# A change to a kernel

A Trainium2 kernel in raw Bass. Each change is traced through the code before it is run; then its result is given, and at the end why.

## The inputs

From the reference program:

~~~python
D_MODEL = 1024
BATCH = 1
SEQ = 2048
DEPTH = 1
DEC_BATCH = 8
DEC_SEQ = 4
PAST_LEN = 16384
PAGE_SIZE = 128
MIX_W = D_MODEL
H_GLA = 4
DV_GLA = MIX_W // 2 // H_GLA
DK_GLA = DV_GLA // 2
GLA_RANK = 16
GLA_TAU = 16.0
H_GDN = 4
DK_GDN = MIX_W // 2 // H_GDN
DV_GDN = DK_GDN
GDN_CONV_W = 4
D_FF = ((8 * D_MODEL // 3) + 127) // 128 * 128
FFN_CONV_W = 3
CHUNK = 32
EPS = 1e-6
GLA_QK = H_GLA * DK_GLA
GLA_V = H_GLA * DV_GLA
GDN_QK = H_GDN * DK_GDN
GDN_V = H_GDN * DV_GDN
GDN_CONV_C = 2 * GDN_QK + GDN_V
IN_SIZES = [GLA_QK, GLA_QK, GLA_V, GLA_V, GLA_RANK, GDN_CONV_C, GDN_V, H_GDN, H_GDN]
N_IN = sum(IN_SIZES)
IN_IDX = list(np.cumsum(IN_SIZES)[:-1].tolist())
kernel_name = "hymba_gla_gdn_convffn_step"
_drawn_inputs = setup_inputs
def setup_inputs(seed: int = 0) -> dict:
    key = jax.random.key(seed)
    ks = jax.random.split(key, 24)
    nrm = jax.random.normal
    f32 = jnp.float32
    dt_min, dt_max = 0.001, 0.1
    dt0 = jnp.exp(jax.random.uniform(ks[13], (DEPTH, H_GDN), f32) * (np.log(dt_max) - np.log(dt_min)) + np.log(dt_min))
    return {
        "x_prompt": nrm(ks[0], (BATCH, SEQ, D_MODEL), f32),
        "x_sample": nrm(ks[1], (DEC_BATCH, DEC_SEQ, D_MODEL), f32),
        "state_gla": 0.3 * nrm(ks[2], (DEPTH, DEC_BATCH, H_GLA, DK_GLA, DV_GLA), f32),
        "state_gdn": 0.1 * nrm(ks[3], (DEPTH, DEC_BATCH, H_GDN, DK_GDN, DV_GDN), f32),
        "state_gdn_conv": nrm(ks[4], (DEPTH, DEC_BATCH, GDN_CONV_W - 1, GDN_CONV_C), f32),
        "state_ffn_conv": nrm(ks[5], (DEPTH, DEC_BATCH, FFN_CONV_W - 1, 2 * D_FF), f32),
        "norm1_g": 1.0 + 0.02 * nrm(ks[6], (DEPTH, D_MODEL), f32),
        "w_in": nrm(ks[7], (DEPTH, D_MODEL, N_IN), f32) * D_MODEL ** -0.5,
        "gla_w_a2": nrm(ks[8], (DEPTH, GLA_RANK, GLA_QK), f32) * GLA_RANK ** -0.5,
        "gla_b_a": 0.1 * nrm(ks[9], (DEPTH, GLA_QK), f32),
        "gla_norm_g": 1.0 + 0.02 * nrm(ks[10], (DEPTH, DV_GLA), f32),
        "gdn_conv_w": nrm(ks[11], (DEPTH, GDN_CONV_W, GDN_CONV_C), f32) * GDN_CONV_W ** -0.5,
        "gdn_a_log": jnp.log(jax.random.uniform(ks[12], (DEPTH, H_GDN), f32, 1.0, 16.0)),
        "gdn_dt_bias": dt0 + jnp.log(-jnp.expm1(-dt0)),
        "gdn_norm_g": 1.0 + 0.02 * nrm(ks[14], (DEPTH, DV_GDN), f32),
        "w_out": nrm(ks[15], (DEPTH, MIX_W, D_MODEL), f32) * MIX_W ** -0.5,
        "norm2_g": 1.0 + 0.02 * nrm(ks[16], (DEPTH, D_MODEL), f32),
        "w_up": nrm(ks[17], (DEPTH, D_MODEL, 2 * D_FF), f32) * D_MODEL ** -0.5,
        "ffn_conv_w": nrm(ks[18], (DEPTH, FFN_CONV_W, 2 * D_FF), f32) * FFN_CONV_W ** -0.5,
        "w_down": nrm(ks[19], (DEPTH, D_FF, D_MODEL), f32) * D_FF ** -0.5,
        "norm_f_g": 1.0 + 0.02 * nrm(ks[20], (D_MODEL,), f32),
    }
def setup_inputs(seed=0):
    import zlib
    import numpy as np
    out = dict(_drawn_inputs(seed))
    spreads = {}
    factors = {'gla_norm_g': 6.229, 'gdn_norm_g': 7.196, 'norm2_g': 2.864, 'norm_f_g': 2.95}
    for name, (base, spread) in spreads.items():
        noise = np.random.default_rng([zlib.crc32(name.encode()), seed]).standard_normal(out[name].shape)
        drawn = base * np.exp(spread * noise) if base else spread * noise
        out[name] = __import__('jax').numpy.asarray(drawn.astype(out[name].dtype))
    for name, factor in factors.items():
        out[name] = (out[name] * factor).astype(out[name].dtype)
    return out
~~~

## The kernel

This version passes the check below. Parts that the changes do not touch are left out, as marked.

~~~python
# ... lines 1 to 6 stand in the diff
I32 = mybir.dt.int32
ALU = mybir.AluOpType
ACT = mybir.ActivationFunctionType
AX_X = mybir.AxisListType.X
D = 1024
T = 2048
NB, TS = 8, 4
S = NB * TS
# ... lines 15 to 17 left out
H = 4
# ... lines 19 to 25 left out
GW = NIN // GROUPS
O_QA, O_VA, O_GA, O_LOW, O_QKV, O_Z, O_BETA, O_DEC = 0, 512, 1024, 1536, 1552, 3088, 3600, 3604
EPS = 1e-6
ABS_BITS = 0x7FFFFFFF
SPANS = [64, 32, 16, 8, 4, 2, 1]
NL = len(SPANS)
SAMPLE_LEVELS = [NL - 2, NL - 1]
# ... lines 33 to 39 stand in the diff
UB = 5
UW = ALL // UB
YT = TILES + 1
A_MQ_GLA, A_MK_GDN, A_TAPS, A_WU, A_X = 9216, 10240, 10752, 11588, 14080
# ... lines 44 to 51 left out
def mixers(nc, arena, s_states_out, x_prompt, x_sample, x_t, state_gla, state_gdn, state_conv, norm1_g, w_in, w_a2, b_a,
           gla_g, conv_w, a_log, dt_bias, gdn_g, w_out, norm2_g, resid, hn_t,
           gla_p, gdn_p, conv_p, gla_s, gdn_s, conv_s, w_up, ffn_taps):
    with ExitStack() as ctx:
        def sb(name, shape, dt=F32):
            return ctx.enter_context(nc.sbuf_tensor(name, shape, dt))
        bank = [ctx.enter_context(nc.psum_tensor(f"mixer_bank{i}", [C, 512], F32)) for i in range(8)]
        w = arena[:, :].rearrange("p (k n) -> p k n", k=KT)
        ident = sb("ident", [C, C])
        ones = sb("ones", [C, C])
        level = sb("level", [C, NL, C])
# ... lines 63 to 93 left out
        qka = sb("qka", [C, 4, C])
# ... lines 95 to 98 left out
        ke = ex
        qe = sb("qe", [C, NL, 2, C])
# ... lines 101 to 104 left out
        at = sb("at", [C, 2, 2, C])
# ... lines 106 to 125 left out
        xi, xit = (shared(qe_, i) for i in range(2))
        pp = (shared(qe_, 2), shared(ex_, 2))
# ... lines 128 to 153 left out
        def sem(name):
            taken.append(ctx.enter_context(nc.semaphore(name)))
            return taken[-1]
# ... lines 157 to 199 left out
        s_qe_made = sem("qe_made")
        s_at_done = sem("at_done")
        s_at_level = sem("at_level")
# ... lines 203 to 229 left out
        s_qk_done = sem("qk_done")
        s_ab_made = sem("ab_made")
        s_ltm_made = sem("ltm_made")
        s_pp_cleared = sem("pp_cleared")
# ... lines 234 to 239 stand in the diff
        s_og_done = sem("og_done")
        s_sg_done = sem("sg_done")
        s_sg_new = sem("sg_new")
        s_wt_done = sem("wt_done")
# ... lines 244 to 283 left out
        s_held = sem("held")
        block = ctx.enter_context(nc.Block())
        def heads(b):
            return bank[b][:, :].rearrange("p (h i) -> p h i", h=H)
        def ring(g):
            return 1 if g == 0 else g % 2
        def blocks(v, l, r):
            span = SPANS[l]
            if len(v.shape) == 2:
                return v.rearrange("p (b r i) -> p b r i", r=2, i=span)[:, :, r, :]
            return v.rearrange("p g (b r i) -> p g b r i", r=2, i=span)[:, :, :, r, :]
# ... lines 295 to 300 stand in the diff
        def _(sp):
            x_columns = x_t.rearrange("(k p) n -> p k n", p=C)
            sp.dma_start(xc[:, :, :], x_columns[:, :, 0:C]).then_inc(s_xc_loaded, 16)
            sp.dma_start(xt[:, :], x_prompt[0:C, :]).then_inc(s_x_loaded, 16)
            def w_group(g):
                cols = slice(g * GW, (g + 1) * GW)
                sp.dma_start(w[:, :, cols], w_in.rearrange("(k p) n -> p k n", p=C)[:, :, cols])\
# ... lines 308 to 319 left out
            for p in range(3):
                cols = slice(p * 512, p * 512 + 512)
                sp.dma_start(taps[p][0:4, :], conv_w[:, cols]).then_inc(s_taps_loaded, 16)
                sp.dma_start(taps[p][4:28, :], state_conv[:, cols]).then_inc(s_taps_loaded, 16)
# ... lines 324 to 329 left out
            def wo_chunks(j, last):
                for i in range(4, last):
                    sp.wait_ge(s_wo_used, 16 * j + i - 3)
                    wo_chunk(j, i)
            def out_stores(t, rows, columns, n, reload):
# ... lines 335 to 339 left out
                sp.sem_inc(s_held, 1)
# ... lines 341 to 353 left out
            with sp.Fori(1, TILES - 2) as t:
                before = sp.snap(t - 1)
# ... lines 356 to 359 left out
                sp.sem_inc(s_held, 1)
# ... lines 361 to 401 left out
            for g in range(2):
                for half, part, slot in X_PARTS:
                    c0 = 2 * N0 * g + N0 * part
# ... lines 405 to 429 left out
        def _(gp):
            gp.memset(ident[:, :], 0.0).then_inc(s_ident_made, 1)
# ... lines 432 to 444 left out
            for l, span in enumerate(SPANS):
                v = level[:, l, :].rearrange("p (b r i) -> p b r i", r=2, i=span)[:, :, 1, :]
# ... lines 447 to 449 left out
            def within(v, pattern, row, length, low):
                steps = pattern if low else [[-p, n] for p, n in pattern]
                return gp.affine_select(out=v, in_=v, compare_op=ALU.is_ge, fill=0.0,
                                        base=0 if low else length - 1, pattern=steps,
                                        channel_multiplier=row if low else -row)
            for low in (True, False):
# ... lines 456 to 458 left out
                for l, span in enumerate(SPANS):
                    v = level[:, l, :].rearrange("p (b r i) -> p b r i", r=2, i=span)[:, :, 1, :]
                    x = within(v, [[-2 * span, C // (2 * span)], [0, span]], 1, span, low)
# ... lines 462 to 464 left out
            gp.tensor_tensor(incl_s[:, :], ident[0:S, 0:S], level[0:S, la_, 0:S], ALU.add)\
# ... lines 466 to 471 left out
            def mixer(t, n, sample, out):
                N = S if sample else C
                levels = SAMPLE_LEVELS if sample else range(NL)
# ... lines 475 to 477 left out
                gp.sem_inc(s_held, 1)
# ... lines 479 to 484 left out
                gp.tensor_tensor(ug[0:N, :, 0:N], m[0:N, 0:N].unsqueeze(1).to_broadcast([N, H, N]),
                                 gg[0:N, :].unsqueeze(2).to_broadcast([N, H, N]), ALU.mult)\
                    .then_inc(s_ug_made, 1)
                inv = list(reversed(levels))
                base = NL * t
                for a, l in enumerate(inv):
                    gp.wait_ge(s_lt_made, n)
                    gp.wait_ge(s_p_done, base + a)
# ... lines 493 to 502 stand in the diff
            gp.wait_ge(s_proj_done, GROUPS * (TILES + 1))
            gp.memset(hs_gla[:, :, :, :], 0.0).then_inc(s_hs_cleared, 1)
            mixer(TILES, TILES + 1, True, True)
# ... lines 506 to 516 left out
        def _(pe):
            def project(m, part, N):
# ... lines 519 to 521 left out
                if quarter == 0:
                    if g in (1, 3):
                        pe.wait_ge(s_proj_out, GROUPS * (m - 1) + g - g // 2)
                    elif g == 2 and (not isinstance(m, int) or m >= 3):
                        pe.wait_ge(s_out_out, 2 * m - 4)
                    elif g >= 4:
# ... lines 528 to 530 left out
                for k in range(quarter * KT // 4, (quarter + 1) * KT // 4):
                    x = pe.matmul(bank[ring(g)][0:N, 0:GW], hnt[:, k, 0:N], w[:, k, g * GW:(g + 1) * GW],
# ... lines 533 to 535 left out
            def project_out(t, part, N, banks_free):
# ... lines 537 to 542 left out
                for k in range(quarter * KT // 4, (quarter + 1) * KT // 4):
                    i = 8 * e + k
                    pe.wait_ge(s_wo_loaded[i % 4], 64 * (t - 1) + 16 * (i // 4 + 1))
                    pe.matmul(bank[0][0:N, :], mixt[k // H][:, k % H, 0:N], wo[i % 4][:, :],
# ... lines 547 to 553 left out
            def turn_heads(t, N):
# ... lines 555 to 557 left out
                for g in range(4):
                    x = pe.transpose(heads(2)[:, g, 0:N], proj[0:N, g * C:(g + 1) * C], ident[0:N, 0:N])
# ... lines 560 to 562 left out
                pe.transpose(bank[6][0:RANK, 0:N], proj[0:N, O_LOW:O_LOW + RANK], ident[0:N, 0:N])\
                    .then_inc(s_turned, 1)
            def mixer(t, n, sample, fill, turn_y, following):
                N = S if sample else C
                levels = list(SAMPLE_LEVELS if sample else range(NL))
# ... lines 568 to 570 left out
                for p in range(3):
                    if p == 2:
                        pe.wait_ge(s_mix_out, 2 * t)
                    for g in range(4):
                        c0 = O_QKV + (4 * p + g) * C
                        x = pe.transpose(heads(3 + p)[:, g, 0:N], proj[0:N, c0:c0 + C], ident[0:N, 0:N])
# ... lines 577 to 582 left out
                fill(0, 2)
                pe.wait_ge(s_g_made, n)
                pe.matmul(bank[6][0:N, 128:128 + H], (incl_s if sample else incl)[0:N, 0:N], gg[0:N, :],
                          start=True, stop=True)
                pe.matmul(bank[6][0:N, 132:132 + H], (seq_s if sample else ones)[0:N, 0:N], gg[0:N, :],
                          start=True, stop=True).then_inc(s_gcum_done, 1)
                fill(2, 4)
# ... lines 590 to 595 left out
                else:
                    x = pe.matmul(bank[2][:, :], ones[:, :], ug[:, :, :].rearrange("p h i -> p (h i)"),
                                  start=True, stop=True)
                x.then_inc(s_grow_done, 1)
                fill(4, 9)
                half = (len(levels) + 1) // 2
                pe.wait_ge(s_qe_made, 2 * t + 1)
# ... lines 603 to 625 stand in the diff
                        for h in range(H):
                            x = pe.matmul(heads(3 + p)[:, h, 0:N], ones[:, :], th_s[:, 4 * p + h, :],
                                          start=True, stop=True)
                    else:
                        x = pe.matmul(bank[3 + p][:, :], ones[:, :],
# ... lines 631 to 633 left out
                fill(18, 20)
                pe.wait_ge(s_gcol_out, n)
                for g in range(2):
                    x = pe.transpose(bank[6][0:N, 256 + g * C:256 + (g + 1) * C], kl[:, g, 0:N], ident[:, :])
                x.then_inc(s_kl_turned, 1)
                pe.wait_ge(s_norm_ln, n)
                for h in range(H):
                    x = pe.transpose(heads(4)[0:N, h, :], cv[:, 8 + h, 0:N], ident[:, :])
                x.then_inc(s_v_turned, 1)
                def gla_out():
                    pe.wait_ge(s_va_copied, n)
                    pe.wait_ge(s_at_level, (NL + 1) * t + len(levels) + 1)
# ... lines 646 to 651 left out
                    for h in range(H):
                        pe.matmul(heads(6)[0:N, h, :], at[0:N, h % 2, h // 2, 0:N], va[0:N, h, :],
# ... lines 654 to 664 left out
                fill(20, 21)
                pe.wait_ge(s_qk_normed, n)
                for h in range(H):
                    x = pe.transpose(heads(3)[0:N, h, :], cv[:, 4 + h, 0:N], ident[:, :])
# ... lines 669 to 677 left out
                fill(21, 22)
# ... lines 679 to 690 left out
                def turn_mixed(g):
# ... lines 692 to 694 left out
                    for h in range(H):
                        x = pe.transpose(heads(7 - 2 * g)[:, h, 0:N], osq[g][0:N, h, :], ident[0:N, 0:N])
                    x.then_inc(s_mix_turned, 1)
                for a, l in enumerate(reversed(levels)):
                    new = pp[a % 2]
                    if a == 5:
                        turn_mixed(0)
                    pe.wait_ge(s_ltm_made, NL * t + a + 1)
                    pe.wait_ge(s_xi_new, (NL - 1) * t + a)
                    for h in range(H):
                        if a:
                            x = pe.matmul(packed(heads(5)[0:N, h, 0:N // 2], l), ltm[0:N, h, 0:N],
                                          blocks(xi[0:N, h, 0:N], l, 0), start=True, stop=True)
# ... lines 708 to 726 stand in the diff
                            x = pe.transpose(heads(4)[0:N, h, 0:N], new[0:N, h, 0:N], ident[0:N, 0:N])
                    x.then_inc(s_dx_done, 1)
                    fill(22 + 2 * a if a == 1 and not sample else 23 + 2 * a, 24 + 2 * a)
                if sample:
                    turn_mixed(0)
                inv_done = NL * t + len(levels)
                pe.wait_ge(s_xit_new, inv_done)
                for h in range(H):
                    x = pe.matmul(heads(5)[:, h, 0:N], kb[0:N, h, :], xit[0:N, h, 0:N], start=True, stop=True)
                x.then_inc(s_wt_done, 1)
                fill(36, 37)
# ... lines 738 to 744 left out
                for h in range(H):
                    pe.matmul(heads(2)[0:N, h, :], xit[0:N, h, 0:N], vb[0:N, h, :], start=True, stop=False)
# ... lines 747 to 754 left out
                fill(37, 38)
                pe.wait_ge(s_xi_new, (NL - 1) * t + len(levels) - 1)
# ... lines 757 to 823 left out
            def fills(t, m, banks_free):
                def fill(i, j):
                    for part in range(i, j):
                        if part < 16 and part % 2 == 0:
                            if t is not None:
                                project_out(t, part // 2, C, banks_free)
                        elif m is not None:
                            project(m, part // 2 if part < 16 else part - 8, C)
# ... lines 832 to 857 left out
        def _(act):
# ... lines 859 to 892 left out
            def mixer(t, n, sample, out, fill, front):
                N = S if sample else C
                levels = list(SAMPLE_LEVELS if sample else range(NL))
                act.wait_ge(s_turned, 5 * t + 2)
                act.wait_ge(s_a_done, t)
                act.copy(lowt[:, 0:N], bank[6][0:RANK, 0:N]).then_inc(s_low_out, 1)
# ... lines 899 to 924 left out
                act.wait_ge(s_at_done, ROUNDS * t)
                act.wait_ge(s_qe_made, 2 * t)
                act.mul(qka[:, 0:2, 0:N], heads(2)[:, 0:2, 0:N], DKA ** -0.5)
                act.copy(qka[:, 2:4, 0:N], heads(2)[:, 2:4, 0:N]).then_inc(s_qka_out, 1)
# ... lines 929 to 984 left out
                act.copy(ked[0:N, :], bank[6][0:N, 256:512]).then_inc(s_ked_out, 1)
# ... lines 986 to 1048 left out
            def fills(n, m):
                def fill(g):
                    if g == 0:
                        act.wait_ge(s_turned, 5 * n)
                    if g == 1:
                        act.wait_ge(s_va_copied, n)
                    if g == 2:
                        act.wait_ge(s_gates_silu, 2 * n)
                    if g == 7:
                        act.wait_ge(s_d_rel, n)
                        act.wait_ge(s_gates_tanh, 3 * n)
                    evacuate(m, g, C)
# ... lines 1061 to 1077 left out
        def _(dve):
            def front_out(m, N):
                dve.wait_ge(s_xc_loaded, 16 * m)
                dve.wait_ge(s_proj_done, GROUPS * (m - 1))
                dve.tensor_tensor(hnt[:, :, 0:N], xc[:, :, 0:N], g1[:, :].unsqueeze(2).to_broadcast([C, KT, N]),
                                  ALU.mult).then_inc(s_hn_out, 1)
            def evacuate_out(t, e, N):
# ... lines 1085 to 1088 left out
                dve.sem_inc(s_held, 1)
                cols = slice(e * 512, e * 512 + 512)
                dve.tensor_tensor(yo[0:N, cols], bank[0][0:N, :], xr[0:N, cols], ALU.add).then_inc(s_out_out, 1)
            def keep_y(t, N):
                dve.wait_ge(s_y_turned, t)
                dve.wait_ge(s_resid_stored, 16 * t)
                for b in range(2):
                    x = dve.tensor_tensor(hs[:, 4 * b:4 * b + 4, 0:N], heads(b)[:, :, 0:N],
                                          g2[:, 4 * b:4 * b + 4].unsqueeze(2).to_broadcast([C, 4, N]), ALU.mult)
                x.then_inc(s_hs_made, 1)
            def mixer(t, n, sample, out, front):
                N = S if sample else C
                levels = list(SAMPLE_LEVELS if sample else range(NL))
# ... lines 1102 to 1104 left out
                dve.sem_inc(s_held, 1)
                dve.tensor_tensor(drel[0:N, :], proj[0:N, O_DEC:O_DEC + H], dtb[0:N, :], ALU.add)\
                    .then_inc(s_d_rel, 1)
                dve.wait_ge(s_d_rel, n)
                dve.tensor_scalar(dabs[0:N, :].bitcast(I32), drel[0:N, :].bitcast(I32), ABS_BITS, None,
# ... lines 1110 to 1128 stand in the diff
                        dve.wait_ge(s_tap, 4 * t + tap)
                    for c in range(CT):
                        if sample:
                            src = cx[:, c, 0:NB * 7].rearrange("p (b i) -> p b i", b=NB)[:, :, tap:tap + TS]
# ... lines 1133 to 1169 left out
                for l in levels + [E_LAST]:
                    span = SPANS[l] if l < NL else (TS if sample else C)
                    width = 2 * span if l < NL else span
                    b = bcum[:, :, 0:N].rearrange("p g (b i) -> p g b i", i=width)
                    dve.tensor_tensor(ex[:, l, :, 0:N].rearrange("p g (b i) -> p g b i", i=width), b,
                                      b[:, :, :, span - 1:span].to_broadcast([C, 2, N // width, width]),
# ... lines 1176 to 1178 left out
                if sample:
                    for l in levels + [E_LAST, E_ZERO]:
# ... lines 1181 to 1190 left out
                dve.wait_ge(s_p_out, NL * t)
# ... lines 1192 to 1196 left out
                dve.tensor_copy(gcol[0:N, :], bank[6][0:N, 128:132])
                dve.tensor_copy(gend[0:N, :], bank[6][0:N, 132:136]).then_inc(s_gcol_out, 1)
# ... lines 1199 to 1203 left out
                half = (len(levels) + 1) // 2
                for some in (levels[:half], levels[half:]):
                    for l in some:
                        dve.tensor_tensor(blocks(qe[:, l, :, 0:N], l, 1), blocks(qka[:, 0:2, 0:N], l, 1),
                                          blocks(ex[:, l, :, 0:N], l, 1), ALU.mult)
                        x = dve.tensor_tensor(blocks(ke[:, l, :, 0:N], l, 0), blocks(qka[:, 2:4, 0:N], l, 0),
                                              blocks(ex[:, l, :, 0:N], l, 0), ALU.mult)
                    if l == levels[-1]:
                        dve.tensor_tensor(q0[:, :, 0:N], qka[:, 0:2, 0:N], ex[:, E_ZERO, :, 0:N], ALU.mult)
                        x = dve.tensor_tensor(kl[:, :, 0:N], qka[:, 2:4, 0:N], ex[:, E_LAST, :, 0:N], ALU.mult)
                    x.then_inc(s_qe_made, 1)
                for g, c0 in enumerate((O_GA, O_Z)):
                    dve.wait_ge(s_gates_tanh, 3 * t + g + 1)
                    dve.scalar_tensor_tensor(out=gate[0:N, g, :, :].rearrange("p h v -> p (h v)"),
                                             in0=gate[0:N, g, :, :].rearrange("p h v -> p (h v)"), scalar=1.0,
# ... lines 1219 to 1232 stand in the diff
                dve.wait_ge(s_conv_tanh, n)
                for p in range(3):
                    x = dve.scalar_tensor_tensor(out=cv[:, 4 * p:4 * p + 4, 0:N],
                                                 in0=tq[:, 4 * p:4 * p + 4, 0:N], scalar=1.0,
# ... lines 1237 to 1253 left out
                dve.tensor_tensor(dti[0:N, :, 0:N], dtt[0:N, :, 0:N],
                                  m_.unsqueeze(1).to_broadcast([N, H, N]), ALU.mult)\
                    .then_inc(s_dti_made, 1)
                if sample:
                    dve.memset(at[0:S, :, :, 0:S], 0.0).then_inc(s_at_cleared, 1)
                    dve.wait_ge(s_at_cleared, 2)
                if sample:
                    turn_levels(0, len(levels))
                    evacuate_out(t, 1, C)
                turn_levels(len(levels) if sample else 6, NL + 1)
# ... lines 1264 to 1271 left out
                dve.tensor_tensor(kb[0:N, :, :], heads(3)[0:N, :, :],
                                  begcol[0:N, :].unsqueeze(2).to_broadcast([N, H, DV]), ALU.mult)\
# ... lines 1274 to 1276 left out
                dve.tensor_tensor(kh[0:N, :, :], heads(3)[0:N, :, :],
                                  gdec[0:N, :].unsqueeze(2).to_broadcast([N, H, DV]), ALU.mult)\
# ... lines 1279 to 1285 left out
                dve.wait_ge(s_ltm_made, NL * t)
# ... lines 1287 to 1295 left out
                if sample:
                    dve.wait_ge(s_qg_made, n)
                    for g in range(2):
                        dve.tensor_tensor(mq_gla[:, g, :, :], cols_s[:, :, :],
                                          q0[:, g, 0:S].unsqueeze(1).to_broadcast([C, NB, S]), ALU.mult)
                    for h in range(H):
                        x = dve.tensor_tensor(mq_gdn[:, h, :, :], cols_s[:, :, :],
                                              cv[:, h, 0:S].unsqueeze(1).to_broadcast([C, NB, S]), ALU.mult)
                    x.then_inc(s_masked_qk, 1)
                    keep_y(t, C)
                def keep_gla():
                    dve.wait_ge(s_sg_done, n)
                    for h in range(H):
                        r = slice(64 * (h % 2), 64 * (h % 2) + 64)
# ... lines 1310 to 1325 left out
                unit = ident[0:N, 0:N].unsqueeze(1).to_broadcast([N, H, N])
                for a, l in enumerate(reversed(levels)):
                    last = a == len(levels) - 1
                    some = [N, H, N // (2 * SPANS[l]), SPANS[l]]
                    new = pp[a % 2][0:N, :, 0:N]
                    extra = NL - len(levels) if last else 0
                    if a == 0 and sample:
                        sum_squares()
                    dve.wait_ge(s_p_done, NL * t + a + 1)
                    dve.wait_ge(s_dx_done, NL * t + a)
                    product = packed(heads(5)[0:N, :, 0:N // 2], l) if a else blocks(heads(5)[0:N, :, 0:N], l, 0)
                    dve.tensor_tensor(blocks(new, l, 0), product,
                                      nbeta[0:N, :].unsqueeze(2).unsqueeze(3).to_broadcast(some), ALU.mult)\
# ... lines 1339 to 1345 stand in the diff
                            keep_gla()
# ... lines 1347 to 1352 stand in the diff
                        dve.wait_ge(s_xit_new, NL * t + a)
                    if 0 < a and not last:
# ... lines 1355 to 1365 stand in the diff
                        gate_out(0)
                if sample:
                    dve.wait_ge(s_wt_out, n)
                    for h in range(H):
                        x = dve.tensor_tensor(mw_gdn[:, h, :, :], cols_s[:, :, :],
                                              wt[:, h, 0:S].unsqueeze(1).to_broadcast([C, NB, S]), ALU.mult)
                    x.then_inc(s_masked_w, 1)
                if sample:
# ... lines 1374 to 1376 left out
                    for h in range(H):
                        eb = ex[:, E_ZERO, h // 2, 0:S].rearrange("p (b i) -> p b i", b=NB)[:, :, TS - 1:TS]
                        x = dve.tensor_tensor(hs_gla[:, h, :, :], hs_gla[:, h, :, :],
                                              eb.to_broadcast([C, NB, DV]), ALU.mult)
                    x.then_inc(s_sg_scaled, 1)
                    dve.wait_ge(s_sg_scaled, 1)
                def add_gla(first, last):
                    for pos in range(first, last):
                        h, q = divmod(pos, 2)
                        r = slice(64 * (h % 2), 64 * (h % 2) + 64)
# ... lines 1387 to 1389 left out
                def add_gdn(first, last):
                    for pos in range(first, last):
# ... lines 1392 to 1399 left out
                if not sample:
                    dve.wait_ge(s_od_done, n)
                    dve.tensor_tensor(hgdn[:, :, :], hgdn[:, :, :],
                                      egrow[:, :, C - 1:C].to_broadcast([C, H, DV]), ALU.mult)\
# ... lines 1404 to 1412 left out
                if sample:
                    add_gla(2, 8)
                    dve.wait_ge(s_od_done, n)
                    for h in range(H):
                        eb = egrow[:, h, 0:S].rearrange("p (b i) -> p b i", b=NB)[:, :, TS - 1:TS]
                        x = dve.tensor_tensor(hs_gdn[:, h, :, :], hs_gdn[:, h, :, :],
                                              eb.to_broadcast([C, NB, DV]), ALU.mult)
# ... lines 1420 to 1426 left out
            for v, x in ((one, 1.0), (eps, EPS), (eps4, 4 * EPS), (lnq, -0.5 * math.log(DV))):
                x = dve.memset(v[:, :], x)
            x.then_inc(s_hs_stored, 16)
            dve.memset(ones[:, :], 1.0)
            dve.memset(hgla[:, :, :], 0.0)
            dve.memset(hgdn[:, :, :], 0.0)
            dve.memset(cx[:, :, 0:3], 0.0).then_inc(s_halo_kept, 1)
            dve.memset(at[:, :, :], 0.0).then_inc(s_at_cleared, 1)
            dve.wait_ge(s_g1_loaded, 16)
            for m in (1, 2):
                front_out(m, C)
            dve.wait_ge(s_masks_made, 6)
            mixer(0, 1, False, False, lambda: front_out(3, C))
# ... lines 1440 to 1451 left out
def mlp(nc, arena, s_states_out, w_up, w_down, norm_f_g, resid, hn_t, y_p, y_s, ffn_p, ffn_s):
    with ExitStack() as ctx:
        def sb(name, shape, dt=F32):
            return ctx.enter_context(nc.sbuf_tensor(name, shape, dt))
# ... lines 1456 to 1465 left out
        bank = [ctx.enter_context(nc.psum_tensor(f"mlp_bank{i}", [C, 512], F32)) for i in range(8)]
        run_bank, p_bank, q_bank = bank[0:2], bank[2], bank[3]
# ... lines 1468 to 1475 left out
        ident = sb("ident_mlp", [C, C])
# ... lines 1477 to 1493 left out
        def sem(name):
            return ctx.enter_context(nc.semaphore(name))
# ... lines 1496 to 1521 left out
        s_m1, s_m2, s_m3, s_m4, s_m5, s_m6, s_m7 = (sem(f"product{i}") for i in range(1, 8))
# ... lines 1523 to 1571 left out
        def _(sp):
            def x_blocks(ps):
# ... lines 1574 to 1576 left out
                for g in range(G):
                    for half, part, slot in X_PARTS:
                        c0 = t0 + 2 * N * g + N * part
                        sp.dma_start(xb[:, slot, :, g * N:(g + 1) * N],
                                     src[:, half * HK:(half + 1) * HK, c0:c0 + N]).then_inc(s_x_in[g], 16)
# ... lines 1582 to 1592 left out
            def start(ps):
# ... lines 1594 to 1596 left out
                for b in range(4):
                    rows = slice(ps * T // 2 + b // 2 * 512, ps * T // 2 + b // 2 * 512 + 512)
                    cols = slice(b % 2 * 512, b % 2 * 512 + 512)
# ... lines 1600 to 1655 left out
        def _(pe):
            def product(out, left, slot, ps, g, first):
# ... lines 1658 to 1663 left out
            def m1(ps, f, p, g):
# ... lines 1665 to 1669 left out
                product(run_bank[(p * ps + g) % 2], wu[p][:, 0, 0:HK, :], B11, ps, g, True).then_inc(s_m1, 1)
            def up(ps, f, p, fill):
# ... lines 1672 to 1675 left out
                for g in range(G):
# ... lines 1677 to 1682 left out
                    product(p_bank, a12, B21, ps, g, True).then_inc(s_m2, 1)
# ... lines 1684 to 1690 left out
                    product(run, ws[p][:, S2, :, :], T2, ps, g, False).then_inc(s_m6, 1)
                    if not (fixed(f, 1) and ps == 0 and g == 0):
                        pe.wait_ge(s_q2_added, J)
                    product(q_bank, ws[p][:, S1, :, :], T1, ps, g, True).then_inc(s_m5, 1)
                    pe.wait_ge(s_u2_out, J + 1)
                    product(run, ws[p][:, S3, :, :], T3, ps, g, False).then_inc(s_m7, 1)
# ... lines 1697 to 1701 left out
                    product(run, a22, T4, ps, g, False).then_inc(s_m4, 1)
                    pe.wait_ge(s_q1_added, J + 1)
                    product(q_bank, ws[p][:, S4, :, :], B22, ps, g, False).then_inc(s_m3, 1)
# ... lines 1705 to 1712 left out
            def down(ps, i, p, half, first, last):
# ... lines 1714 to 1719 left out
                for o in range(14 * half + first, 14 * half + min(last, 14)):
# ... lines 1721 to 1727 left out
                    pe.matmul(bank[4 + o % 4][:, :], left, right, start=True, stop=True).then_inc(s_down_done, 1)
# ... lines 1729 to 1785 left out
        def _(act):
            def m1_out(ps, f, p, g):
                N = PASSES[ps][2]
                c0 = 2 + 2 * N * g
# ... lines 1790 to 1794 left out
                act.copy(raw[p][0][:, c0:c0 + N], run_bank[(p * ps + g) % 2][:, 0:N]).then_inc(s_m1_out, 1)
            def first_taps(ps, f, p, g):
                _, G, N, _, _ = PASSES[ps]
                J = group(ps, f, g)
                c0 = 2 * N * g
# ... lines 1800 to 1824 left out
            def up(ps, f, p):
                _, G, N, _, _ = PASSES[ps]
                for g in range(G):
                    J = group(ps, f, g)
                    run = run_bank[(p * ps + g) % 2]
                    c0 = 2 + 2 * N * g
# ... lines 1831 to 1835 left out
                    act.copy(raw[p][0][:, c0 + N:c0 + 2 * N], run[:, 0:N]).then_inc(s_u2_out, 1)
                    act.wait_ge(s_m7, J + 1)
                    act.copy(raw[p][1][:, c0 + N:c0 + 2 * N], run[:, 0:N]).then_inc(s_u3_out, 1)
# ... lines 1839 to 1841 left out
                    act.copy(raw[p][1][:, c0:c0 + N], run[:, 0:N]).then_inc(s_c21_out, 1)
# ... lines 1843 to 1884 left out
        def _(gp):
# ... lines 1886 to 1905 left out
            def taps(ps, f, p):
# ... lines 1907 to 1910 left out
                gp.sem_inc(s_gp_held_mlp, 1)
# ... lines 1912 to 1914 left out
                gp.sem_inc(s_gp_held_mlp, 1)
# ... lines 1916 to 1920 left out
            def keep(ps, f, p):
# ... lines 1922 to 1925 left out
                gp.sem_inc(s_gp_held_mlp, 1)
# ... lines 1927 to 1936 left out
                gp.sem_inc(s_gp_held_mlp, 1)
# ... lines 1938 to 1963 left out
            gp.memset(ident[:, :], 0.0).then_inc(s_ident_made, 1)
# ... lines 1965 to 1985 left out
        def _(dve):
            def add(ps, f, p, g, between=(), behind=()):
                N = PASSES[ps][2]
                J = group(ps, f, g)
                c0 = 2 + 2 * N * g
# ... lines 1991 to 2032 left out
            def conv(ps, f, p, g, a, i):
                _, G, N, _, _ = PASSES[ps]
                J = group(ps, f, g)
                c0 = 2 * N * g
# ... lines 2037 to 2079 left out
            def down(ps, i, half):
                n = first_out(ps, i)
                for o in range(14 * half, OUTS[ps] if half else 14):
# ... lines 2083 to 2087 left out
                    dve.tensor_tensor(v, v, bank[4 + o % 4][:, :], ALU.add).then_inc(s_y_added, 1)
# ... lines 2089 to 2115 left out
            def close(ps):
                n, o = first_out(ps, PAIRS - 1), 0
                order = ORDER + (8,) * ps
                for k, t in enumerate(order):
# ... lines 2120 to 2122 left out
                    for e in range(2):
# ... lines 2124 to 2127 left out
                        if t == 8:
                            dve.tensor_copy(v, bank[4 + o % 4][0:N, :]).then_inc(s_y_added, 1)
                        else:
                            dve.tensor_tensor(v, v, bank[4 + o % 4][0:N, :], ALU.add).then_inc(s_y_added, 1)
# ... lines 2132 to 2144 left out
            def pair(ps, i, p):
                act_part, (first, second) = (partial(act_parts, ps, i - 1, 1 - p),), weight_parts(ps, i - 1)
                last = up(ps, i, p, 0, (((), act_part), (first, second)))
# ... lines 2148 to 2152 left out
                last = up(ps, i, p, 1, combine_parts(ps) if closing else ())
# ... lines 2154 to 2221 left out
~~~

## The check

Each version is built for the chip and then run in the instruction-level simulator with its race detector on. The run must end, and the outputs must be finite and agree with the reference within bounds. A version can fail by a data race, a semaphore race, a deadlock, NaN or inf, wrong values, a read of memory that it has not written, or a refusal by the build. The simulator fills memory that was never written with NaN and refuses most reads of bytes that still belong to an earlier tile.

## Change 1, to the kernel above

~~~diff
--- before.py
+++ after.py
@@ -1,6 +1,7 @@
 import math
 from contextlib import ExitStack
 from functools import partial
+from itertools import product as every
 import concourse.bass as bass
 from concourse import mybir
 F32 = mybir.dt.float32
@@ -33,7 +34,8 @@
 E_LAST, E_ZERO = NL, NL + 1
 LN_AND_EXP = "natural_log_exp_and_others"
 NE = NL + 2
-ROUNDS = (NL + 1) // 2
+ROUND = 3
+ROUNDS = (NL + ROUND) // ROUND
 DFF = 2816
 FT = DFF // C
 ALL = T + S
@@ -234,6 +236,7 @@
         s_p_done = sem("p_done")
         s_p_out = sem("p_out")
         s_dx_done = sem("dx_done")
+        s_xi_turned = sem("xi_turned")
         s_xi_new = sem("xi_new")
         s_xit_new = sem("xit_new")
         s_qg_made = sem("qg_made")
@@ -295,6 +298,21 @@
         def packed(v, l):
             names = "p (b i) -> p b i" if len(v.shape) == 2 else "p g (b i) -> p g b i"
             return v.rearrange(names, i=SPANS[l])
+        def level_out(a, l, e, N):
+            n = N // 2 if l < NL else N
+            c0 = 128 * (a % ROUND) if l < NL else 256
+            return bank[5 + 2 * e][0:N, c0:c0 + 2 * (64 if l < NL else 128)]\
+                .rearrange("p (g i) -> p g i", g=2)[:, :, 0:n]
+        def strips(l, N):
+            span = SPANS[l] if l < NL else 1
+            if l == NL:
+                return [(slice(k, k + S), slice(k, k + S), slice(k, k + S)) for k in range(0, N, S)]
+            if span < S:
+                return [(slice(k, k + S), slice(k, k + S), slice(k // 2, k // 2 + S // 2)) for k in range(0, N, S)]
+            return [(slice(k + i, k + i + S), slice(k + span, k + 2 * span), slice(k // 2, k // 2 + span))
+                    for k in range(0, N, 2 * span) for i in range(0, span, S)]
+        def queries_of(v, l):
+            return blocks(v, l, 1) if SPANS[l] < S else v
         def halves(b):
             return bank[b][:, 0:2 * C].rearrange("p (g i) -> p g i", g=2)
         @block.sync
@@ -493,10 +511,11 @@
                     gp.tensor_tensor(ltm[0:N, :, 0:N], lt[0:N, :, 0:N],
                                      level[0:N, l, 0:N].unsqueeze(1).to_broadcast([N, H, N]), ALU.mult)\
                         .then_inc(s_ltm_made, 1)
-                    if a >= 2:
-                        gp.wait_ge(s_dx_done, base + a - 1)
-                        gp.sem_inc(s_held, 1)
-                    gp.memset(blocks(pp[a % 2][0:N, :, 0:N], l, 1), 0.0).then_inc(s_pp_cleared, 1)
+                    if a in (0, len(inv) - 1):
+                        if a >= 2:
+                            gp.wait_ge(s_dx_done, base + a - 1)
+                            gp.sem_inc(s_held, 1)
+                        gp.memset(blocks(pp[a % 2][0:N, :, 0:N], l, 1), 0.0).then_inc(s_pp_cleared, 1)
             mixer(0, 1, False, False)
             with gp.Fori(1, TILES) as t:
                 mixer(t, gp.snap(t + 1), False, True)
@@ -603,23 +622,25 @@
                 pe.wait_ge(s_a_abs, n)
                 pe.wait_ge(s_a_min, n)
                 for a, l in enumerate(levels + [NL]):
-                    if a // 2 * 2 <= half < a // 2 * 2 + 2 and a % 2 == 0 or a == half == 1:
-                        pe.wait_ge(s_qe_made, 2 * n)
-                    if a >= 2 and a % 2 == 0:
-                        fill(*((9, 16) if sample else ((9, 11), (11, 13), (13, 16))[a // 2 - 1]))
-                        pe.wait_ge(s_at_level, (NL + 1) * t + a)
-                    for h in range(H):
-                        p0 = 64 * (h % 2)
-                        out = heads(5 + 2 * (h % 2))[0:N, 2 * (a % 2) + h // 2, :]
+                    if a % ROUND == 0:
+                        if a:
+                            fill(*((9, 12), (12, 16))[a // ROUND - 1])
+                            pe.wait_ge(s_at_level, (NL + 1) * t + a)
+                        if a <= half < a + ROUND:
+                            pe.wait_ge(s_qe_made, 2 * n)
+                    for g, (keys, queries, cols), e in every(range(2), strips(l, N), range(2)):
+                        out = level_out(a, l, e, N)[keys, g, cols]
+                        r = slice(64 * e, 64 * e + 64)
                         if l < NL:
-                            x = pe.matmul(packed(out[:, 0:N // 2], l), ke[p0:p0 + 64, l, h // 2, 0:N],
-                                          blocks(qe[p0:p0 + 64, l, h // 2, 0:N], l, 1), start=True, stop=True)
+                            if SPANS[l] < S:
+                                out = packed(out, l)
+                            x = pe.matmul(out, ke[r, l, g, keys], queries_of(qe[r, l, g, queries], l),
+                                          start=True, stop=True)
                         else:
-                            x = pe.matmul(out[:, 0:N], qka[p0:p0 + 64, 2 + h // 2, 0:N],
-                                          qka[p0:p0 + 64, h // 2, 0:N], start=True, stop=True)
-                    if a % 2 or l == NL:
+                            x = pe.matmul(out, qka[r, 2 + g, keys], qka[r, g, queries], start=True, stop=True)
+                    if a % ROUND == ROUND - 1 or l == NL:
                         x.then_inc(s_at_done, 1)
-                fill(16, 18)
+                fill(9 if sample else 16, 18)
                 pe.wait_ge(s_conv_sq, n)
                 for p in range(2):
                     if sample:
@@ -708,19 +729,24 @@
                         else:
                             x = pe.transpose(heads(5)[0:N, h, 0:N], ltm[0:N, h, 0:N], ident[0:N, 0:N])
                     x.then_inc(s_p_done, 1)
+                    if a >= 2:
+                        for h in range(H):
+                            x = pe.transpose(heads(4)[0:N, h, 0:N], xi[0:N, h, 0:N], ident[0:N, 0:N])
+                        x.then_inc(s_xi_turned, 1)
                     if a == 1 and not sample:
                         turn_y()
                     else:
                         fill(22 + 2 * a, 23 + 2 * a)
+                    last = a == len(levels) - 1
                     pe.wait_ge(s_p_out, NL * t + a + 1)
-                    pe.wait_ge(s_pp_cleared, NL * t + a + 1)
+                    if a == 0 or last:
+                        pe.wait_ge(s_pp_cleared, 2 * t + last + 1)
                     pe.wait_ge(s_xit_new, NL * t + a)
-                    if 0 < a < len(levels) - 1:
-                        for h in range(H):
-                            pe.matmul(packed(heads(3)[0:N, h, 0:N // 2], l), xit[0:N, h, 0:N],
-                                      blocks(new[0:N, h, 0:N], l, 0), start=True, stop=True)
                     for h in range(H):
-                        if a:
+                        if 0 < a and not last:
+                            x = pe.matmul(packed(heads(3)[0:N, h, 0:N // 2], l), xit[0:N, h, 0:N],
+                                          blocks(new[0:N, h, 0:N], l, 0), start=True, stop=True)
+                        elif a:
                             x = pe.matmul(packed(heads(4)[0:N, h, 0:N // 2], l), new[0:N, h, 0:N],
                                           blocks(xit[0:N, h, 0:N], l, 1), start=True, stop=True)
                         else:
@@ -1110,19 +1136,19 @@
                                   ALU.bitwise_and).then_inc(s_d_abs, 1)
                 def turn_levels(first, last):
                     for a, l in list(enumerate(levels + [NL]))[first:last]:
-                        dve.wait_ge(s_at_done, ROUNDS * t + a // 2 + 1)
+                        dve.wait_ge(s_at_done, ROUNDS * t + a // ROUND + 1)
                         dve.wait_ge(s_at_level, (NL + 1) * t + a)
                         dve.sem_inc(s_held, 1)
                         for e in range(2):
-                            out, new = at[0:N, e, :, 0:N], heads(5 + 2 * e)[0:N, 2 * (a % 2):2 * (a % 2) + 2, :]
+                            out, new = at[0:N, e, :, 0:N], level_out(a, l, e, N)
                             if l < NL:
                                 msk = blocks(level[0:N, l, 0:N].bitcast(I32), l, 1).unsqueeze(1)
                                 x = dve.copy_predicated(blocks(out, l, 1),
                                                         msk.to_broadcast([N, 2, N // (2 * SPANS[l]), SPANS[l]]),
-                                                        packed(new[:, :, 0:N // 2], l))
+                                                        packed(new, l))
                             else:
                                 msk = ident[0:N, 0:N].bitcast(I32).unsqueeze(1)
-                                x = dve.copy_predicated(out, msk.to_broadcast([N, 2, N]), new[:, :, 0:N])
+                                x = dve.copy_predicated(out, msk.to_broadcast([N, 2, N]), new)
                         x.then_inc(s_at_level, 1)
                 def conv_tap(tap):
                     if tap:
@@ -1219,14 +1245,13 @@
                                              in1=proj[0:N, c0:c0 + H * DV], op0=ALU.add, op1=ALU.mult)\
                         .then_inc(s_gates_silu, 1)
                 if not sample:
-                    turn_levels(0, 2)
+                    turn_levels(0, ROUND)
                 conv_tap(2)
                 if not sample:
-                    turn_levels(2, 4)
+                    turn_levels(ROUND, 2 * ROUND)
                 conv_tap(3)
                 if not sample:
                     dve.tensor_copy(cx[:, :, 0:3], cx[:, :, C:C + 3]).then_inc(s_halo_kept, 1)
-                    turn_levels(4, 6)
                 if out and not sample:
                     evacuate_out(t, 1, C)
                 tq = th_s if sample else th
@@ -1339,7 +1364,7 @@
                         .then_inc(s_p_out, 1 + extra)
                     if a == 0:
                         dve.wait_ge(s_p_out, NL * t + 1)
-                        dve.wait_ge(s_pp_cleared, NL * t + 1)
+                        dve.wait_ge(s_pp_cleared, 2 * t + 1)
                         dve.tensor_tensor(xi[0:N, :, 0:N], unit, new, ALU.add)\
                             .then_inc(s_xi_new, 1)
                         if not sample:
@@ -1347,6 +1372,11 @@
                             sum_squares()
                     if a == 1 and out and not sample:
                         keep_y(t, C)
+                    if a >= 2:
+                        dve.wait_ge(s_xi_turned, (NL - 2) * t + a - 1)
+                        before = levels[len(levels) - a]
+                        dve.tensor_copy(blocks(xit[0:N, :, 0:N], before, 1), blocks(heads(4)[0:N, :, 0:N], before, 1))\
+                            .then_inc(s_xit_new, 1)
                     dve.wait_ge(s_dx_done, NL * t + a + 1)
                     if a:
                         dve.wait_ge(s_xi_new, (NL - 1) * t + a)
@@ -1355,11 +1385,11 @@
                         v = blocks(xi[0:N, :, 0:N], l, 0)
                         dve.tensor_tensor(v, v, packed(heads(3)[0:N, :, 0:N // 2], l), ALU.add)\
                             .then_inc(s_xi_new, 1)
-                    if a:
+                    if a and last:
                         v = blocks(xit[0:N, :, 0:N], l, 1)
                         dve.tensor_tensor(v, v, packed(heads(4)[0:N, :, 0:N // 2], l), ALU.add)\
                             .then_inc(s_xit_new, 1)
-                    else:
+                    elif a == 0:
                         dve.tensor_tensor(xit[0:N, :, 0:N], unit, heads(4)[0:N, :, 0:N], ALU.add)\
                             .then_inc(s_xit_new, 1)
                     if a == min(3, len(levels) - 1):
~~~

### Trace

1. Diff in order:
   - Import `product as every`. `mlp` keeps its own local `product`.
   - `ROUNDS` goes from 4 to (7+3)//3 = 3.
   - New semaphore `s_xi_turned`.
   - Helpers `level_out` (banks 5, 7), `strips` and `queries_of`.
   - gp: the memset of `pp` runs only at a = 0 and the last a.
   - PE: score matmuls in rounds of three, cut into 32-key strips; fills regrouped.
   - PE inverse: new transpose of `xi` into bank 4; the middle update of bank 4 is gone.
   - DVE: `turn_levels` uses the new layout and split, waits on `s_pp_cleared` change, and `xit` is copied from bank 4.

2. Layout. For l < NL, `c0 = 128 * (a % ROUND)` with two groups of 64 columns: a=0 takes 0..127, a=1 128..255, a=2 256..383. a=3,4,5 repeat that; a=6 takes 0..127. a=7 (NL) takes 256..511. Nothing overlaps inside a round, and 512 fp32 is exactly one bank. For the sample, a=0,1 take the first two slots with n=16, and a=2 is NL at 256 with n=32. Disjoint.

3. Strips.
   - Span 64: k=0, i=0 and 32: keys 0..31 and 32..63, queries 64..127, cols 0..63.
   - Span 32: k=0 and 64: keys k..k+31, queries k+32..k+63, cols k/2..k/2+31.
   - Span 16: keys and queries k..k+31. `queries_of` keeps the upper 16, and cols k/2..k/2+15 pack as one block of 16. Span 1 packs 16 blocks of 1.
   - NL: four diagonal 32x32 blocks.

   A pair selected by the level mask has its key in the lower half and its query in the upper half of one 2*span block. For span at most 16 that block lies in one 32 strip, so every selected element is written. The two-dimensional branch of `blocks` gets a 2-D operand. Operand shapes: stationary [64,32], moving [64,16..64], output [32,16..64]. They agree.

4. Legality. Row starts are 0 or 64 with K=64. Output starts are 0, 32, 64, 96 with 32 partitions, which the Trainium skill's TensorE page allows. Its PSUM page warns that different row tiles must not write one bank together. Here `e=0` always uses rows 0..63 and bank 5, and `e=1` rows 64..127 and bank 7. Alternating e therefore alternates banks too. Different column tiles may share a bank. Every matmul is start and stop, so clearing bits loses no sum.

5. Does `copy_predicated` read elements that no strip writes? Yes: at a=0, partitions 64..127 of the slot, and for small spans the blocks off the diagonal; NL leaves its off-diagonal blocks too. Bank 5 was filled by `heads(3 + p)` at p=2. The first-tile writers of bank 7 are not all printed. If those bytes are NaN, the mask is zero exactly there, because `level` and `ident` are zero outside the pairs of step 3. The destination `at` keeps what it held there. Stale bytes do not reach `at` through a predicated copy. Whether the simulator objects to the mere read is not settled by the printed lines, so this risk stays open. Ordering of that read is fine: the earlier bank writers are PE instructions, complete before `s_at_done`.

6. Score semaphores. `s_at_done` rises at a=2, 5, 7: three per tile. DVE waits 3t+1, 3t+2, 3t+3 by a//3. Sample at t=16: a=2 is both `ROUND - 1` and NL, one increment to 49, and DVE waits 49. PE waits `s_at_level` 8t+3 before a=3 and 8t+6 before a=6, so no bank is rewritten while DVE reads it. `half` is 4 for a tile: the wait 2n falls at a=3, before level 4 is used. Levels 0..2 need only 2t+1. For the sample half = 1, so the wait is at a=0.

7. Could the fills deadlock? Tile: DVE turns 0..2, tap 2, turns 3..5, tap 3, then `evacuate_out(t, 1, C)`. PE issues fill(9,12), round two, fill(12,16), and only then waits for at_level 6. The last output quarter (part 14) precedes that wait, and DVE turns 3..5 before the evacuation. No cycle. Sample: one round, then fill(9,18). DVE turns a=0,1, evacuates after part 14, then turns a=2, whose increment is already there. ACT's parts between are left out. The part order is the same and all parts 9..17 appear once.

8. `pp` clearing. gp increments twice per mixer: values 2t+1 and 2t+2. PE waits the same at a=0 and last, and DVE waits 2t+1. At t=16 the sample's a=0 and a=1 give 33 and 34. Middle levels use only `blocks(new, l, 0)`, so stale upper columns are unread. a=0 reads all of `new` and the last uses all of it as the stationary operand; both are cleared. Last memset, a=6 on `pp[0]`, waits `s_dx_done` base+5, which a=4, the previous user of `pp[0]`, raises. DVE's a=6 write touches columns 0..63, the memset 64..127. Disjoint.

9. `xit` by transpose. At a=2 PE has waited `s_xi_new` 6t+2, so `xi` holds level a=1. It transposes into bank 4 and raises `s_xi_turned` to 5t+1; DVE waits (NL-2)t+a-1 = 5t+1. `before = levels[7-2] = levels[5]`, the level of a=1. The upper-block columns of X transposed are the upper-block rows of X, just where the a=1 update landed. At a=6 it is `levels[1]`, count 5t+5. The sample has a at most 1, so it neither increments nor waits.

10. `s_xit_new` count: a=0 gives 1, copies at a=2..6 bring it to 6, the last update to 7. `inv_done` is 7t+7. PE waits 7t+a: at a=1 value 1, at a=2 value 2, at a=6 value 6. DVE's own waits match. For the sample a=0 and a=1 give 2, matching `len(levels)`.

11. Bank 4 and `xit` hazards. PE transposing at a=3 has already waited 7t+2, DVE's copy at a=2. At a=2 it had waited 7t+1 during a=1. The last packed product into bank 4 comes after 7t+6, past DVE's copy of that trip. DVE writes `xit` at a only after `s_dx_done` 7t+a, so PE's reads in a-1 are complete. DVE alters `xi` after `s_dx_done` 7t+a+1; the Trainium skill's TensorE page says matmuls complete in program order, so the transpose is over. DVE reads bank 4 only after `s_xi_turned`, while PE waits for its copy: no collision.

12. Could PE and DVE wait on each other at a≥2? PE's transpose needs `s_xi_new` of a-1, which DVE gave before. DVE posts `s_p_out` before waiting for `s_xi_turned`, and then the copy frees PE. No cycle. The middle `x` is bound by the bank 3 matmul, so `s_dx_done` still rises once per level.

13. Weighing: counts, banks and the algebra close. The riskiest new access is the masked read of bank 7 elements without a writer in the round; `copy_predicated` with zero mask there keeps them out of `at`. The riskiest new ordering, the copy of `xit`, closes with `dve.wait_ge(s_xi_turned, (NL - 2) * t + a - 1)`. The forecast is a pass, with an uninitialised read as the remaining doubt.

Verdict before the run: it passes the check (chance of passing: 77 in 100).

### Result

The version read memory that it had not written, or went out of bounds.

~~~text
RuntimeError: Attempt to read data for psum tensor mixer_bank7 (id: 8) accessed memory that's partially uninitialized
~~~

## Trying a fix

Step 5 left this fault open: `turn_levels` hands whole `level_out` slots of `mixer_bank7`, the bank for e = 1, to `copy_predicated`, masked elements included, while the strips write only part. One repair is to initialise the entire bank once, before the first tile; bank 5 is filled by `heads(3 + p)` at p=2.

~~~diff
--- before.py
+++ after.py
@@ -1458,4 +1458,5 @@
                 x = dve.memset(v[:, :], x)
             x.then_inc(s_hs_stored, 16)
+            dve.memset(bank[7][:, :], 0.0)
             dve.memset(ones[:, :], 1.0)
             dve.memset(hgla[:, :, :], 0.0)
~~~

One fp32 memset covers all 128 partitions and 512 columns, so every masked element has a written value from the first round on. It precedes the first `s_hn_out` increment, on which the projections, and so all later writes of bank 7, likely depend. No count changes, and every score matmul starts afresh. The remaining risks are an unprinted earlier use of bank 7 and a fault in the new `xit` path that this stop hid; both look small. Chance of passing: 84 in 100.

The patched version passed the check.

The run confirms that initialised bytes in bank 7 satisfy the check, and that the rewritten inverse path passes behind it; the patched version was not run on a chip. The results are those that the unpatched program would compute, because the added value is masked away, so the memset only quiets the check. It gives up no overlap inside the tiles. The forecast's link from `s_hn_out` to later writes of the bank rests on left-out lines.

## Why change 1 failed

The rule comes from the check: a read of unwritten PSUM fails, even where the predicate discards the value. Before the change, each score matmul wrote all N partitions and all the columns that `copy_predicated` then read, so no earlier writer of the bank was needed.

The added zeros change no result: `level` and `ident` are zero at every element that the strips omit, and `at` keeps what it held there. By the code, a chip would discard the same bytes (not run).

The trace in hindsight. Step 5 reached the right place and weighed it wrongly. "Stale bytes do not reach `at` through a predicated copy" answers whether values are wrong, while the check also fails "a read of memory that it has not written". Treating the mere read as an open doubt assumed that a masked operand might be exempt.

The printed lines already pointed one way: `project` uses `bank[ring(g)]`, which is 0 or 1, the convolution transposes use banks 3 to 5, and `turn_mixed(0)` comes after the scores. Nothing printed fills bank 7 before its first masked read. Left-out lines may fill some of its columns, so which slot failed first stays unsettled; the patched version covers them all.

Step 13 then ranked this below a pass. Recounted, 49 for the sample's `s_at_done`, 33 and 34 for `s_pp_cleared`, 5t+1 for the first `s_xi_turned` and 7t+7 for `inv_done` hold.

To carry over. When a matmul is cut so that it writes only part of a PSUM slot, compare the written region with the full operand of each later read, masked reads included, in the first iteration. A zero predicate protects the result, but this checker still rejects a read of bytes that nothing has written yet.
